# A change to a kernel

A Trainium2 kernel in Tile. Each change is traced through the code before it is run; then its result is given, and at the end why.

## The inputs

From the reference program:

~~~python
D_MODEL = 1024
BATCH = 1
SEQ = 512
DEPTH = 1
DEC_BATCH = 8
DEC_SEQ = 1
PAST_LEN = 2048
PAGE_SIZE = 128
HEAD_DIM = 64
ATTN_Q_HEADS = 8
ATTN_KV_HEADS = 2
ATTN_GROUP = ATTN_Q_HEADS // ATTN_KV_HEADS
WINDOW = 128
HG_HEADS = 4
HG_DK = 128
HG_DV = 128
HG_CHUNK = 64
FFN_DIM = 2816
EPS = 1e-6
ATTN_Q_W = ATTN_Q_HEADS * HEAD_DIM
ATTN_KV_W = ATTN_KV_HEADS * HEAD_DIM
HG_K_W = HG_HEADS * HG_DK
HG_V_W = HG_HEADS * HG_DV
SPLIT_SIZES = (ATTN_Q_W, ATTN_KV_W, ATTN_KV_W, HG_K_W, HG_K_W, HG_V_W, HG_V_W, D_MODEL, D_MODEL)
IN_WIDTH = sum(SPLIT_SIZES)
kernel_name = "hybrid_swa_hgrn2_macaron_step"
_drawn_inputs = setup_inputs
def setup_inputs(seed: int = 0) -> dict:
    key = jax.random.key(seed)
    ks = jax.random.split(key, 32)
    f32 = jnp.float32
    def nrm(k, shape, scale):
        return jax.random.normal(k, shape, f32) * scale
    def gain(k, shape):
        return 1.0 + 0.05 * jax.random.normal(k, shape, f32)
    D, F = D_MODEL, FFN_DIM
    return {
        "x_prompt": nrm(ks[0], (BATCH, SEQ, D), 1.0),
        "x_sample": nrm(ks[1], (DEC_BATCH, DEC_SEQ, D), 1.0),
        "cache_k": nrm(ks[2], (DEPTH, DEC_BATCH, WINDOW, ATTN_KV_HEADS, HEAD_DIM), 1.0),
        "cache_v": nrm(ks[3], (DEPTH, DEC_BATCH, WINDOW, ATTN_KV_HEADS, HEAD_DIM), 1.0),
        "state_hgrn": nrm(ks[4], (DEPTH, DEC_BATCH, HG_HEADS, HG_DK, HG_DV), 0.5),
        "norm_ffn1_pre": gain(ks[5], (DEPTH, D)),
        "norm_ffn1_post": gain(ks[6], (DEPTH, D)),
        "w_ffn1_gate": nrm(ks[7], (DEPTH, D, F), D ** -0.5),
        "w_ffn1_up": nrm(ks[8], (DEPTH, D, F), D ** -0.5),
        "w_ffn1_down": nrm(ks[9], (DEPTH, F, D), F ** -0.5),
        "norm_mix_pre": gain(ks[10], (DEPTH, D)),
        "norm_mix_post": gain(ks[11], (DEPTH, D)),
        "w_in": nrm(ks[12], (DEPTH, D, IN_WIDTH), D ** -0.5),
        "attn_sinks": nrm(ks[13], (DEPTH, ATTN_Q_HEADS), 0.5),
        "hgrn_lb_logits": nrm(ks[14], (DEPTH + 1, HG_K_W), 0.1),
        "hgrn_norm": gain(ks[15], (DEPTH, HG_DV)),
        "w_attn_out": nrm(ks[16], (DEPTH, ATTN_Q_W, D), ATTN_Q_W ** -0.5),
        "w_hgrn_out": nrm(ks[17], (DEPTH, HG_V_W, D), HG_V_W ** -0.5),
        "w_out": nrm(ks[18], (DEPTH, D, D), D ** -0.5),
        "norm_ffn2_pre": gain(ks[19], (DEPTH, D)),
        "norm_ffn2_post": gain(ks[20], (DEPTH, D)),
        "w_ffn2_gate": nrm(ks[21], (DEPTH, D, F), D ** -0.5),
        "w_ffn2_up": nrm(ks[22], (DEPTH, D, F), D ** -0.5),
        "w_ffn2_down": nrm(ks[23], (DEPTH, F, D), F ** -0.5),
    }
def setup_inputs(seed=0):
    import zlib
    import numpy as np
    out = dict(_drawn_inputs(seed))
    spreads = {}
    factors = {'attn_sinks': 8.0, 'norm_ffn2_post': 3.686}
    for name, (base, spread) in spreads.items():
        noise = np.random.default_rng([zlib.crc32(name.encode()), seed]).standard_normal(out[name].shape)
        drawn = base * np.exp(spread * noise) if base else spread * noise
        out[name] = __import__('jax').numpy.asarray(drawn.astype(out[name].dtype))
    for name, factor in factors.items():
        out[name] = (out[name] * factor).astype(out[name].dtype)
    return out
~~~

## The kernel

This version passes the check below. Parts that the changes do not touch are left out, as marked.

~~~python
from contextlib import ExitStack
import concourse.bass as bass
import concourse.tile as tile
from concourse import mybir
from concourse.masks import make_identity
from concourse._compat import with_exitstack
F32 = mybir.dt.float32
F32R = mybir.dt.float32r
BF16 = mybir.dt.bfloat16
U8 = mybir.dt.uint8
AF = mybir.ActivationFunctionType
ALU = mybir.AluOpType
AX = mybir.AxisListType
TABLES = {AF.Ln: "natural_log_exp_and_others", AF.Exp: "natural_log_exp_and_others", AF.Silu: "silu_and_others",
          AF.Sigmoid: "sigmoid_and_others"}
P = 128
D = 1024
KT = D // P
FFN = 2816
SEQ = 512
NS = 8
NTOK = SEQ + NS
EPS = 1e-6
HALF = ((0, 256), (256, 264))
HEADS = 4
QH = 8
KVH = 2
HD = 64
NBLK = SEQ // P
NSLOT = 42
BACKLOG = 2500
RESERVE = 2
LOOK = 3
MARGIN = 200
SLACK = 150
RAW_BUFS = 3
TMPS = 6
C_Q, C_K, C_V, C_HQ, C_F, C_I, C_G, C_GA, C_GH = 0, 512, 640, 768, 1280, 1792, 2304, 2816, 3840
class Chunk:
    def __init__(self, srcs, nk, perm=False):
        self.srcs = srcs
        self.perm = perm
        self.raw = {}
        self.nk = nk
        step = (nk + 1) // 2 if nk > 4 else nk
        self.pieces = [(k, min(nk, k + step)) for k in range(0, nk, step)]
        self.hl = []
        self.depth = step
        self.fresh = True
        self.pending = 0
class Clock:
    SIGNAL = 60.0
    def __init__(self):
        self.busy = dict.fromkeys(("pe", "dve", "act", "pool", "dma"), 0.0)
        self.written, self.used = {}, {}
        self.rings = {}
        self.latest = 0.0
    def alloc(self, name, tag, bufs):
        ring = self.rings.setdefault(tag, [])
        ring.append(name)
        floor = self.last_use(ring.pop(0)) if len(ring) > bufs else 0.0
        self.written[name] = {(0, 1 << 30): floor}
        self.used[name] = {}
    def last_use(self, name):
        return max([*self.written.get(name, {}).values(), *self.used.get(name, {}).values()], default=0.0)
    def free_at(self, tag, bufs, n):
        ring = self.rings.get(tag, [])
        k = len(ring) + n - bufs
        return max([self.last_use(m) for m in ring[:max(0, k)]], default=0.0)
    @staticmethod
    def region(ap):
        dims = list(ap.ap)
        row = max(1, dims[0][0])
        lo = ap.offset % row
        return ap.tensor.name, lo, lo + 1 + sum(st * (n - 1) for st, n in dims[1:])
    def ready(self, ap):
        name, lo, hi = self.region(ap)
        return max([t for (a, b), t in self.written.get(name, {}).items() if a < hi and lo < b], default=0.0)
    def run(self, key, ns, outs, ins, tail=0.0):
        start = self.busy[key]
        for ap in ins:
            start = max(start, self.ready(ap) + self.SIGNAL)
        for ap in outs:
            name, lo, hi = self.region(ap)
            start = max(start, self.ready(ap))
            start = max([start] + [t + self.SIGNAL for (a, b), t in self.used.get(name, {}).items() if a < hi and lo < b])
        end = start + ns
        self.busy[key] = end
        for ap in ins:
            name, lo, hi = self.region(ap)
            u = self.used.setdefault(name, {})
            u[lo, hi] = max(u.get((lo, hi), 0.0), end)
        for ap in outs:
            name, lo, hi = self.region(ap)
            w = self.written.setdefault(name, {})
            for k in [k for k in w if lo <= k[0] and k[1] <= hi]:
                del w[k]
            w[lo, hi] = end + tail
        self.latest = max(self.latest, end + tail)
        return end
def is_ap(v):
    return hasattr(v, "ap") and hasattr(v, "tensor")
class Timed:
    def __init__(self, clock, eng, key, fixed, rate):
        self.clock, self.eng, self.key, self.fixed, self.rate = clock, eng, key, fixed, rate
    def __getattr__(self, op):
        fn = getattr(self.eng, op)
        def call(*args, **kw):
            r = fn(*args, **kw)
            aps = [v for v in args if is_ap(v)]
            out = kw.get("out", aps[0] if aps else None)
            ins = [v for v in (*aps, *kw.values()) if is_ap(v) and v is not out and v is not kw.get("accum_out")]
            outs = [v for v in (out, kw.get("accum_out")) if v is not None]
            n = 1
            for d in (ins[0] if op == "tensor_reduce" else out).shape[1:]:
                n *= d
            self.clock.run(self.key, self.fixed + self.rate * n, outs, ins)
            return r
        return call
class TimedPE:
    def __init__(self, clock, eng):
        self.clock, self.eng = clock, eng
    def matmul(self, out, w, x, **kw):
        self.eng.matmul(out, w, x, **kw)
        n = 1
        for d in x.shape[1:]:
            n *= d
        m = w.shape[1]
        if x.dtype == F32:
            t = max(n * 1.7, 3.33 * m if n * 4 < m * 3 else 0.0)
        elif x.dtype == F32R and n < 256:
            t = 213
        else:
            t = n / 2.4 + 3
        self.clock.run("pe", t, [out], [w, x])
    def transpose(self, out, x, ident):
        self.eng.transpose(out, x, ident)
        self.clock.run("pe", 113 if x.shape[0] > 64 else 60, [out], [x])
class TimedDMA:
    def __init__(self, clock, eng):
        self.clock, self.eng = clock, eng
    def dma_start(self, out, src):
        self.eng.dma_start(out, src)
        n = 4
        for d in out.shape:
            n *= d
        self.clock.run("dma", 60 + n / 300.0, [out], [src], 2000.0)
class Clocked:
    def __init__(self, clock, nc):
        self.tensor = TimedPE(clock, nc.tensor)
        self.vector = Timed(clock, nc.vector, "dve", 65, 1.04)
        self.scalar = Timed(clock, nc.scalar, "act", 40, 0.9)
        self.gpsimd = Timed(clock, nc.gpsimd, "pool", 100, 2.2)
        self.sync = TimedDMA(clock, nc.sync)
        self.act_dma = TimedDMA(clock, nc.scalar)
class Net:
    def __init__(self, ctx, tc, a, o):
        self.tc, self.raw_nc, self.a, self.o = tc, tc.nc, a, o
        self.clock = Clock()
        self.nc = Clocked(self.clock, tc.nc)
        pool = lambda n, b, **kw: ctx.enter_context(tc.tile_pool(name=n, bufs=b, **kw))
        self.cp = pool("consts", 1)
        self.sp = pool("slots", 1)
        self.rawp = pool("raw", RAW_BUFS)
        self.tp = pool("tmp", TMPS)
        self.ssp = pool("ssq", 4)
        self.rp = pool("rstd", 2)
        psum = bass.MemoryType.PSUM
        self.accp = pool("acc", 4, space=psum)
        self.mp = pool("misc", 3, space=psum)
        self.hp = pool("hold", 1, space=psum)
        self.free = list(range(NSLOT))
        self.uid = 0
        self.chunks, self.pieces = [], []
        self.dma_at = self.split_at = self.low_at = self.done = 0
        self.ahead = 4
        self.busy = self.clock.busy
        self.side = []
        self.deferred = []
        self.stamp = self.tmps = 0
        self.lows = set()
        self.chain = [None, None]
        self.hready = [0, 0]
        self.table_set = None
    def name(self, s):
        self.uid += 1
        return f"{s}_{self.uid}"
    @property
    def now(self):
        return self.busy["pe"]
    def mark(self):
        return self.clock.latest + MARGIN
    def table(self, name):
        if self.table_set != name:
            self.raw_nc.scalar.preload_act_table_set(name)
            self.table_set = name
            self.clock.run("act", 1283, [], [])
    def act(self, out, src, func, **kw):
        if func in TABLES:
            self.table(TABLES[func])
        self.nc.scalar.activation(out, src, func, **kw)
    def tile(self, pool, shape, dt, tag, bufs):
        t = pool.tile(shape, dt, name=self.name(tag), tag=tag)
        self.clock.alloc(t[:].tensor.name, tag, bufs)
        return t
    def slot(self, dt=F32, shape=(2, NTOK)):
        i = self.free.pop(0)
        t = self.tile(self.sp, [P, 2 * NTOK], dt, f"s{i}", 1)
        n = shape[0] * shape[1] if len(shape) == 2 else shape[0]
        v = t[:, :n]
        if len(shape) == 2:
            v = v.rearrange("p (a b) -> p a b", a=shape[0])
        return Slot(i, t, v)
    def release(self, *slots):
        for s in slots:
            self.free.append(s.i)
    def const(self, shape, dt, name):
        return self.cp.tile(shape, dt, name=name, tag=name)
    def tmp(self, w=264):
        while self.deferred and not self.stamp and min(d[0] for d in self.deferred) <= self.tmps + 1 - TMPS:
            self.flush(True)
        self.tmps += 1
        t = self.tile(self.tp, [P, 264], F32, "t", TMPS)
        return t[:, :w]
    def acc(self):
        return self.tile(self.accp, [P, 512], F32, "acc", 4)
    def misc(self):
        return self.tile(self.mp, [P, 512], F32, "mi", 3)
    def hold(self):
        self.flush_all()
        return self.tile(self.hp, [P, 512], F32, "ho", 1)
    def plan(self, chunk):
        self.chunks.append(chunk)
        for i in range(len(chunk.pieces)):
            self.pieces.append((len(self.chunks) - 1, i))
        return chunk
    def wchunk(self, w, r0, nk, c0, cw=256):
        src = w[r0:r0 + nk * P, c0:c0 + cw].rearrange("(k p) c -> p k c", p=P)
        return self.plan(Chunk([(slice(0, P), slice(0, cw), src)], nk))
    def reorder(self, chunks, order):
        at = [i for i, (ci, _) in enumerate(self.pieces) if self.chunks[ci] in chunks]
        for i, (c, pi) in zip(at, order):
            self.pieces[i] = (self.chunks.index(c), pi)
    def issue_dma(self):
        while self.dma_at < len(self.pieces) and self.dma_at < self.low_at + RAW_BUFS:
            ci, pi = self.pieces[self.dma_at]
            c = self.chunks[ci]
            k0, k1 = c.pieces[pi]
            raw = self.tile(self.rawp, [P, 4, 256], F32, "raw", RAW_BUFS)
            c.raw[pi] = raw
            for ps, cs, src in c.srcs:
                self.nc.sync.dma_start(raw[ps, :k1 - k0, cs], src[:, k0:k1, :])
            self.dma_at += 1
    def split_piece(self):
        nc = self.nc
        ci, pi = self.pieces[self.split_at]
        c = self.chunks[ci]
        k0, k1 = c.pieces[pi]
        raw = c.raw[pi][:, :k1 - k0, :]
        c.hl.append([self.slot(F32R, (k1 - k0, 256)) for _ in (0, 1)])
        hi, lo = (s.v for s in c.hl[pi])
        views = [(hi, lo, raw)]
        if c.perm:
            dst = lambda v, j: v.rearrange("p k (t j d) -> p j k t d", j=2, t=2)[:, j]
            src = lambda v, j: v.rearrange("p k (j t d) -> p j k t d", j=2, t=2)[:, j]
            views = [(dst(hi, j), dst(lo, j), src(raw, j)) for j in (0, 1)]
        for h, l, r in views:
            nc.scalar.copy(h, r)
        def low():
            n = (k1 - k0) * 256
            t = self.clock.ready(hi)
            slow = max(self.busy["pool"], t) + 2.2 * n > max(self.busy["dve"], t) + 1.1 * n
            for h, l, r in views:
                (nc.vector if slow else nc.gpsimd).tensor_tensor(l, r, h.bitcast(F32), ALU.subtract)
            c.pending -= 1
            self.lows.add(at)
            while self.low_at in self.lows:
                self.low_at += 1
            self.issue_dma()
        c.pending += 1
        at = self.split_at
        self.later(low, hi, "dve")
        self.split_at += 1
    def later(self, fn, src, key):
        self.deferred.append((self.stamp or self.tmps, fn, src, key))
    def flush(self, force=False):
        d, self.deferred = self.deferred, []
        kept = []
        for e in d:
            stamp, fn, src, key = e
            if force or self.clock.ready(src) <= max(self.now, self.busy[key]) + SLACK:
                self.stamp = stamp
                fn()
            else:
                kept.append(e)
        self.deferred = kept + self.deferred
        self.stamp = 0
    def flush_all(self):
        while self.deferred:
            self.flush(True)
    def may_split(self):
        want = max([t.slots for t in self.side], default=0)
        if self.split_at >= self.dma_at:
            return False
        ci, pi = self.pieces[self.split_at]
        if self.clock.ready(self.chunks[ci].raw[pi][:]) > max(self.now, self.busy["act"]) + SLACK:
            return False
        return len(self.free) > 3 + want and self.split_at < len(self.pieces) and self.pieces[self.split_at][0] < self.done + self.ahead
    def feed(self):
        if self.may_split():
            self.split_piece()
    def need(self, c, k=None):
        pi = len(c.pieces) - 1 if k is None else k // c.depth
        while len(c.hl) <= pi:
            self.split_piece()
            self.flush_all()
    def retire(self, *cs):
        self.done += len(cs)
        for c in cs:
            for hl in c.hl:
                self.release(*hl)
    def products(self, ps, c, m, k, off, w, rhs):
        nc = self.nc
        wh, wl = (s.v[:, k % c.depth, m * P:(m + 1) * P] for s in c.hl[k // c.depth])
        xh, xl = rhs(k, off, w)
        nc.tensor.matmul(ps, wh, xh, start=(k == 0), stop=False)
        nc.tensor.matmul(ps, wh, xl, start=False, stop=False)
        nc.tensor.matmul(ps, wl, xh, start=False, stop=(k == c.nk - 1))
    def evac(self, fn, ps):
        fn(ps)
    def unit(self, c, m, half, rhs, evac):
# ... lines 332 to 338 left out
        for k in range(c.nk):
            self.products(ps, c, m, k, off, w, rhs)
            if k == 3 and c.nk > 4:
                self.flush()
                self.tick()
# ... lines 344 to 368 left out
    def ensure_h(self, half, k):
        g = self.chain[half]
        while self.hready[half] < min(KT, k):
            if g.over:
                self.flush(True)
            else:
                self.step(g)
    def launch(self, gen, front=False):
        t = Task(gen)
        self.side.insert(0, t) if front else self.side.append(t)
        return t
    def step(self, t):
        self.clock.latest = self.now
        try:
            w = next(t.gen)
            t.slots = 0
            if isinstance(w, Slots):
                t.slots, w = w.n, w.wait
            t.wait = self.mark() if w is None else w
        except StopIteration:
            t.over = True
            if t in self.side:
                self.side.remove(t)
    def behind(self):
        return max(self.busy[k] for k in ("dve", "act", "pool")) > self.now + BACKLOG or self.clock.free_at("mi", 3, 2) > self.now
    def tick(self):
        self.feed()
        for t in list(self.side):
            for _ in range(3):
                if t.over or t.wait > self.now or self.behind():
                    break
                if t.slots and len(self.free) < t.slots + RESERVE:
                    break
                self.step(t)
    def finish(self, *tasks):
        for t in tasks:
            while not t.over:
                self.step(t)
        self.flush_all()
    def setup(self):
        nc, a = self.nc, self.a
# ... lines 410 to 423 left out
    def load_gains(self, names):
        for _ in self.gains_steps(names):
            pass
# ... lines 427 to 445 left out
    def load_nat(self, blocks):
        for i in blocks:
            s, n = self.x_nat[i]
            src = self.a["x_prompt"][0, i * P:(i + 1) * P, :] if i < 4 else self.a["x_sample"][:, 0, :]
            self.nc.sync.dma_start(s.t[:n, :D], src)
    def gain(self, n, k):
        return self.gains[n][:, k:k + 1]
    def mean_rstd(self, ps, out, n):
        self.act(out, ps, AF.Ln, bias=self.eps[:out.shape[0]], scale=1.0 / n)
        self.act(out, out, AF.Exp, scale=-0.5)
    def load_x(self, half):
# ... lines 457 to 461 left out
        rb = self.tile(self.rp, [P, 264], F32, "r", 2)[:, :w]
# ... lines 463 to 465 left out
        for j, i in enumerate(blocks):
            s, n = self.x_nat[i]
            self.act(junk.t[:n, :D], s.t[:n, :D], AF.Square, accum_out=ss[:n, j:j + 1])
        nb = len(blocks)
        self.mean_rstd(ss[:, :nb], ss[:, 4:4 + nb], D)
# ... lines 471 to 493 left out
    def x(self, k):
        return self.xT[k // 2].v[:, k % 2, :]
    def norm_in(self, k, half, gname, r):
        nc = self.nc
        off, w = HALF[half]
        if half == 0:
            self.h[k] = self.slot(F32R)
        hv = self.h[k].v
        hf = self.tmp(w)
        nc.vector.scalar_tensor_tensor(hf, self.x(k)[:, off:off + w], self.gain(gname, k), r, ALU.mult, ALU.mult)
        def done():
            self.hready[half] = k + 1
        self.split_act(hv[:, 0, off:off + w], hv[:, 1, off:off + w], hf, pool=True, done=done)
    def split_act(self, hi, lo, src, pool=False, done=None):
        nc = self.nc
        def low():
            (nc.gpsimd if pool else nc.vector).tensor_tensor(lo, src, hi.bitcast(F32), ALU.subtract)
            if done:
                done()
        def high():
            nc.scalar.copy(hi, src)
            low() if pool else self.later(low, hi, "dve")
        self.later(high, src, "act")
    def h_rhs(self, k, off, w):
        v = self.h[k].v
        return v[:, 0, off:off + w], v[:, 1, off:off + w]
    def sum_sq(self, src, ssd, half):
# ... lines 521 to 524 left out
        if len(parts) < 2:
            t = self.tile(self.ssp, [P, 264], F32, "ss", 4)[:, :w]
            parts.append(t)
            self.act(t, src, AF.Square)
        else:
# ... lines 530 to 534 left out
            else:
                self.later(lambda: nc.vector.tensor_tensor(t, t, sq, ALU.add), sq, "dve")
    def rstd(self, parts, w):
        nc = self.nc
        ps = self.misc()[:, :w]
        for i, t in enumerate(parts):
            nc.tensor.matmul(ps, self.ones[:], t, start=(i == 0), stop=(i == len(parts) - 1))
        r = self.tile(self.rp, [P, 264], F32, "r", 2)[:, :w]
        self.mean_rstd(ps, r, D)
        return r
    def yv(self, k):
        return self.y[k // 2].v[:, k % 2, :]
    def enter(self, half, post, pre):
        self.hready[half] = 0
        if half == 0:
            self.h = [None] * KT
        self.chain[half] = self.launch(self.residual(half, post, pre, self.y, self.yss), front=True)
    def residual(self, half, post, pre, ys, yss):
# ... lines 553 to 555 left out
        yield self.busy["pool"] + 1000
        self.flush_all()
        r = self.rstd(yss[half], w)
        ssd = {}
# ... lines 560 to 574 left out
        yield self.now
        self.flush_all()
        yield self.mark() + 500
        r = self.rstd(ssd[half], w)
# ... lines 579 to 581 left out
    def plan_ffn(self, wg, wu, wd):
        groups = ((0, 3), (3, 7), (7, 11))
        plan = []
        for c0, c1 in groups:
            gu = [(self.wchunk(wg, 0, KT, c * 256), self.wchunk(wu, 0, KT, c * 256)) for c in range(c0, c1)]
            nk = 2 * (c1 - c0)
            dn = [self.wchunk(wd, c0 * 256, nk, c * 256) for c in range(4)]
            plan.append((gu, dn))
        g, u = plan[0][0][0]
        self.reorder((g, u), ((g, 0), (u, 0), (g, 1), (u, 1)))
        return plan
    def run_ffn(self, plan, end):
        self.u = None
        for gi, (gu, dn) in enumerate(plan):
# ... lines 596 to 599 left out
            for c, half in order:
                if gi == 0 and c == 0:
                    self.group([u for m in range(2) for u in self.gate_up(gu[c], m, half, 2 * c + m)], half)
                else:
# ... lines 604 to 613 left out
            last = gi == 2
            self.flush_all()
            if last:
                self.table(TABLES[AF.Ln])
# ... lines 618 to 622 left out
            for c, half in order:
                if last and half == 1 and c == 0:
                    end(0)
                for m in range(2):
# ... lines 627 to 636 left out
        def gate(ps):
            st["s"] = self.tmp(w)
            self.act(st["s"], ps, AF.Silu)
        def up(ps):
            uf = st["s"]
            nc.vector.tensor_tensor(uf, ps, uf, ALU.mult)
            self.split_act(uv[:, 0, off:off + w], uv[:, 1, off:off + w], uf)
        return [(gu[0], m, gate), (gu[1], m, up)]
    def down(self, c, m, half, j, first, last):
        def rhs(k, off, w):
            v = self.u[k].v
            return v[:, 0, off:off + w], v[:, 1, off:off + w]
        self.unit(c, m, half, rhs, lambda ps: self.put_y(ps, half, j, first, last))
    def put_y(self, ps, half, j, first, last):
        nc = self.nc
        off, w = HALF[half]
        y = self.yv(j)[:, off:off + w]
        if first:
            nc.scalar.copy(y, ps)
        else:
            nc.vector.tensor_tensor(y, y, ps, ALU.add)
        if last:
            yss = self.yss
            self.later(lambda: self.sum_sq(y, yss, half), y, "act")
# ... lines 661 to 683 left out
    def __init__(self, gen):
        self.gen, self.wait, self.slots, self.over = gen, 0.0, 0, False
class Slots:
    def __init__(self, n, wait=None):
        self.n, self.wait = n, wait
class Slot:
    def __init__(self, i, t, v):
        self.i, self.t, self.v = i, t, v
class Mix:
    def __init__(self, net):
        self.n = net
        self.nc = net.nc
# ... lines 696 to 746 left out
    def plan(self):
# ... lines 748 to 750 left out
        def win(key, col):
            c[key] = n.wchunk(wi, 0, KT, col)
        hg = (("f", C_F), ("q", C_HQ), ("i", C_I))
        for key, col in hg:
# ... lines 755 to 761 left out
        for key, col in hg:
# ... lines 763 to 778 left out
        self.c = c
    def run(self, end):
        n, c = self.n, self.c
        self.pair = [{k: n.slot(F32, (1040,)) for k in "fqi"}, None]
        def ev(key, mm, half):
            return lambda ps: self.put(key, mm, half, ps)
        def proj(key, half):
            for mm in range(2):
                n.unit(c[key], mm, half, n.h_rhs, ev(key, mm, half))
        def both(*keys):
            for half in (0, 1):
                for k in keys:
                    proj(k, half)
                    if half == 1:
                        n.retire(c[k])
# ... lines 794 to 823 left out
        n.finish(attn, sig)
        n.flush_all()
        for i in range(4):
            for half in (0, 1):
# ... lines 828 to 837 left out
        n.finish(recur, gates)
        n.flush_all()
        n.table(TABLES[AF.Ln])
        n.ahead = 4
# ... lines 842 to 850 left out
        n.yss = {}
        n.flush_all()
        for half in (0, 1):
            if half:
# ... lines 855 to 863 left out
    def m_rhs(self, k, off, w):
        v = self.m[k].v
        return v[:, 0, off:off + w], v[:, 1, off:off + w]
    def put(self, key, m, half, ps):
        nc = self.nc
        off, w = HALF[half]
        if key[0] in "fqi" and len(key) == 2:
            self.put_pair(self.pair[int(key[1])][key[0]].v, m, half, ps)
        elif key == "kv":
            nc.scalar.copy(self.kv.v[:, m, off:off + w], ps)
        elif key.startswith("aq"):
            nc.scalar.copy(self.aq[int(key[2])].v[:, m, off:off + w], ps)
        elif key.startswith("ga"):
            nc.scalar.copy(self.ga[int(key[2])].v[:, m, off:off + w], ps)
        elif key.startswith("gh"):
            nc.scalar.copy(self.gh[int(key[2])].v[:, m, off:off + w], ps)
        else:
            self.put_pair(self.g[int(key[1])].v, m, half, ps)
    def put_pair(self, dst, m, half, ps):
        nc = self.nc
        nc.scalar.copy(dst[:, m * SEQ + half * 256:m * SEQ + half * 256 + 256], ps[:, :256])
        if half:
            nc.vector.tensor_copy(dst[:, 2 * SEQ + m * NS:2 * SEQ + (m + 1) * NS], ps[:, 256:264])
    def parts(self, src):
        return lambda k, off, w: (src[k].v[:, 0, off:off + w], src[k].v[:, 1, off:off + w])
    def attn_unit(self, i, m, half):
        off, w = HALF[half]
        ga = self.ga[i].v[:, m, off:off + w]
        self.n.unit(self.c[f"ao{i}"], m, half, self.parts(self.oa),
                    lambda ps: self.nc.vector.tensor_tensor(ga, ps, ga, ALU.mult))
    def hgrn_unit(self, i, m, half):
        n, nc = self.n, self.nc
        off, w = HALF[half]
        ga, gh = (g[i].v[:, m, off:off + w] for g in (self.ga, self.gh))
        mv = self.m[2 * i + m].v
        def evac(ps):
            t = n.tmp(w)
            nc.vector.tensor_tensor(t, ps, gh, ALU.mult)
            nc.vector.tensor_tensor(t, t, ga, ALU.add)
            n.split_act(mv[:, 0, off:off + w], mv[:, 1, off:off + w], t, pool=True)
        n.unit(self.c[f"ho{i}"], m, half, self.parts(self.oh), evac)
    def sigmoids(self, slots):
        for s in slots:
            v = s.v.rearrange("p a b -> p (a b)")
            self.n.act(v, v, AF.Sigmoid)
            yield
    def recurrence(self):
        yield from self.hgrn(0)
        while "pair1" not in self.done:
            yield self.n.now + 1
        yield from self.hgrn(1)
        yield from self.sample_hgrn()
        self.done.add("o")
    def attend(self):
        yield Slots(4)
        yield from self.attention()
        yield Slots(3)
        yield from self.sample_attention()
    def hgrn(self, p):
# ... lines 923 to 961 left out
        A = As.v[:, :1024].rearrange("p (h b d) -> p h b d", h=2, b=NBLK)
# ... lines 963 to 965 left out
        def make(h, zv, full=False):
            nb = 1024 // h if full else 512 // h
            C, K, Q, Z = (view(v, nb) for v in (c, k, q, zv))
            L, R = slice(0, h), slice(h, 2 * h)
            if h == 1 and not full:
                nc.gpsimd.tensor_copy(Z[:, :, L], K[:, :, L])
            else:
# ... lines 973 to 981 left out
        def level(l, left, right):
            for m in range(2):
                ps = n.misc()
                for b in range(NBLK):
                    nc.tensor.matmul(ps[:, b * P:(b + 1) * P], blk(left, m, b), blk(right, m, b), start=True, stop=True)
                nc.vector.copy_predicated(A[:, m], self.lmask[:, l:l + 1, :].to_broadcast([P, NBLK, P]),
                                          ps[:, :].rearrange("p (b d) -> p b d", b=NBLK))
# ... lines 989 to 1052 left out
                    mm(ps[:, t], vn[:, m, 2], x1[:, m, 1], start=False, stop=False)
                mm(ps[:, t], vn[:, m, 2 + j], A[:, m, 2 + j], start=False, stop=True)
            ov = os.v[:, m * SEQ:(m + 1) * SEQ]
            nc.scalar.copy(ov, ps)
            sq = zz[0].v[:, m * SEQ:(m + 1) * SEQ]
            n.act(sq, ps, AF.Square)
            yield
        for m in range(2):
            ps = n.misc()
            sq = zz[0].v[:, m * SEQ:(m + 1) * SEQ]
            nc.tensor.matmul(ps, n.ones[:], sq, start=True, stop=True)
            r = zz[1].v[:, m * SEQ:(m + 1) * SEQ]
            n.mean_rstd(ps, r, P)
            ov = os.v[:, m * SEQ:(m + 1) * SEQ]
            nc.vector.scalar_tensor_tensor(ov, ov, n.gain("hgrn_norm", 0), r, ALU.mult, ALU.mult)
            yield
        n.release(vs, As, xs, x1s, *zz)
    def attention(self):
        n, nc = self.n, self.nc
        kT, vT = self.kv.v[:, 0, :], self.kv.v[:, 1, :]
        pslots = [n.slot(F32, (1040,)) for _ in range(3)]
        vs = n.slot(F32, (1040,))
        vn = vs.v[:, :512].rearrange("p (b d) -> p b d", b=NBLK)
        knew = vs.v[:, 512:640]
        self.new = n.const([NS, 2, P], F32, "new_kv")
        ps = n.misc()
        for b in range(NBLK):
            nc.tensor.transpose(ps[:, b * P:(b + 1) * P], vT[:, b * P:(b + 1) * P], n.ident[:])
        nc.scalar.copy(vs.v[:, :512], ps)
        ps = n.misc()
        nc.tensor.transpose(ps[:, :P], kT[:, 3 * P:4 * P], n.ident[:])
        nc.tensor.transpose(ps[:NS, P:2 * P], kT[:, SEQ:], n.ident[:])
        nc.tensor.transpose(ps[:NS, 2 * P:3 * P], vT[:, SEQ:], n.ident[:])
        nc.scalar.copy(knew, ps[:, :P])
        nc.vector.tensor_copy(self.new[:].rearrange("p j d -> p (j d)"), ps[:NS, P:3 * P])
        flat = lambda t: t.rearrange("o w h d -> (o w) (h d)")
        nc.sync.dma_start(flat(n.o[2][0]), knew)
        nc.sync.dma_start(flat(n.o[3][0]), vn[:, 3, :])
        for j in (0, 1):
            src = n.a["cache_k" if j == 0 else "cache_v"][0].rearrange("s w h d -> s w (h d)")
            dst = n.o[5 + j][0].rearrange("s w h d -> s w (h d)")
            nc.sync.dma_start(dst[:, :P - 1, :], src[:, 1:, :])
            nc.sync.dma_start(dst[:, P - 1, :], self.new[:, j, :])
        yield
        self.oa = []
        bufs = [pslots[j // 2].v[:, (j % 2) * 512:(j % 2) * 512 + 512] for j in range(6)]
        pbuf, tbuf = bufs[:3], bufs[3:]
        small = [n.const([P, 10], F32, f"asm{j}") for j in range(4)]
        items = [(t, b) for t in range(4) for b in range(NBLK)]
        st = {}
        def scores(i):
            t, b = items[i]
            qT = self.aq[t // 2].v[:, t % 2, :]
            sm = small[i % 4]
            w, k0 = (256, (b - 1) * P) if b else (P, 0)
            pv = [n.misc()[:, :w] for _ in (0, 1)]
            for e in range(2):
                nc.tensor.matmul(pv[e], self.identb[:], self.amask[:, 256 - w:], start=True, stop=False)
            for e in range(2):
                r = slice(e * HD, (e + 1) * HD)
                nc.tensor.matmul(pv[e], qT[r, b * P:(b + 1) * P], kT[r, k0:k0 + w], start=False, stop=True)
            for e in range(2):
                nc.vector.tensor_reduce(sm[:, e:e + 1], pv[e], AX.X, ALU.max)
            sk = lambda s: s[:].rearrange("p (e t) -> p t e", e=2)[:, t, :]
            nc.vector.scalar_tensor_tensor(sm[:, 2:4], sm[:, 0:2], -HD ** -0.5, sk(self.nsink), ALU.mult, ALU.min)
            nc.vector.tensor_tensor(sm[:, 4:6], sm[:, 2:4], sk(self.sink), ALU.add)
            pb = pbuf[i % 3][:, :2 * w].rearrange("p (e w) -> p e w", e=2)
            for e in range(2):
                n.act(pb[:, e, :], pv[e], AF.Exp, bias=sm[:, 2 + e:3 + e], scale=HD ** -0.5,
                                     accum_out=sm[:, 6 + e:7 + e])
            n.act(sm[:, 4:6], sm[:, 4:6], AF.Exp)
            st[i] = (pb, w, sm)
        def normalise(i):
            pb, w, sm = st[i]
            nc.vector.tensor_tensor(sm[:, 6:8], sm[:, 6:8], sm[:, 4:6], ALU.add)
            nc.vector.reciprocal(sm[:, 8:10], sm[:, 6:8])
            for e in range(2):
                nc.vector.tensor_scalar(pb[:, e, :], pb[:, e, :], sm[:, 8 + e:9 + e], None, ALU.mult)
        def transpose(i):
            pb, w, sm = st[i]
            ps = n.misc()
            nj = w // P
            for e in range(2):
                for j in range(nj):
                    o = (e * nj + j) * P
                    nc.tensor.transpose(ps[:, o:o + P], pb[:, e, j * P:(j + 1) * P], n.ident[:])
            nc.scalar.copy(tbuf[i % 3][:, :2 * w], ps[:, :2 * w])
        def values(i):
            t, b = items[i]
            _, w, _ = st[i]
            nj = w // P
            if b == 0:
                self.ops = n.hold()
            for e in range(2):
                for j in range(nj):
                    o = (e * nj + j) * P
                    kb = b - nj + 1 + j
                    nc.tensor.matmul(self.ops[e * HD:(e + 1) * HD, b * P:(b + 1) * P], vn[:, kb, e * HD:(e + 1) * HD],
                                     tbuf[i % 3][:, o:o + P], start=(j == 0), stop=(j == nj - 1))
            if b == NBLK - 1:
                s = n.slot(F32R)
                self.oa.append(s)
                n.split_act(s.v[:, 0, :SEQ], s.v[:, 1, :SEQ], self.ops[:])
            del st[i]
        N = len(items)
        for i in range(N + 4):
            if 0 <= i - 4 < N:
                values(i - 4)
            if 0 <= i - 2 < N:
                transpose(i - 2)
            if 0 <= i - 1 < N:
                normalise(i - 1)
            ready = n.mark()
            if i < N:
                scores(i)
            yield ready
        self.qb = n.const([P, NS, QH], F32, "qbd")
        nc.gpsimd.memset(self.qb[:], 0.0)
        for t in range(4):
            for e in range(2):
                r = slice(e * HD, (e + 1) * HD)
                nc.gpsimd.tensor_copy(self.qb[r, :, t + 4 * e], self.aq[t // 2].v[r, t % 2, SEQ:])
        n.release(vs, self.kv, *self.aq, *pslots)
    def sample_attention(self):
        n, nc = self.n, self.nc
        nat, kts, vsl = (n.slot(F32, (1040,)) for _ in range(3))
        pl = nat
        v3 = lambda s: s.v[:, :1024].rearrange("p (s d) -> p s d", s=NS)
        Kn, KT_, Vn = v3(nat), v3(kts), v3(vsl)
        for j, dst in ((0, Kn), (1, Vn)):
            src = n.a["cache_k" if j == 0 else "cache_v"][0].rearrange("s w h d -> w s (h d)")
            nc.act_dma.dma_start(dst[:P - 1], src[1:])
            nc.act_dma.dma_start(dst[P - 1:P], self.new[:, j, :])
        yield n.now + 7000
        for g in range(2):
            ps = n.misc()
            for s in range(4):
                nc.tensor.transpose(ps[:, s * P:(s + 1) * P], Kn[:, 4 * g + s, :], n.ident[:])
            nc.scalar.copy(KT_[:, 4 * g:4 * g + 4].rearrange("p s d -> p (s d)"), ps)
            yield
        Pv = v3(pl)[:NS]
        sm = n.const([QH, 4, NS], F32, "ssm")
        banks = []
        for g in range(2):
            ps = n.misc()
            banks.append(ps)
            for s in range(4):
                nc.tensor.matmul(ps[:QH, s * P:(s + 1) * P], self.qb[:, 4 * g + s, :], KT_[:, 4 * g + s, :], start=True, stop=True)
            p3 = ps[:QH, :].rearrange("p (s d) -> p s d", s=4)
            gs = slice(4 * g, 4 * g + 4)
            nc.vector.tensor_reduce(sm[:, 0, gs], p3, AX.X, ALU.max)
            nc.vector.tensor_scalar(sm[:, 1, gs], sm[:, 0, gs], -HD ** -0.5, self.sinkc[:, 1:2], ALU.mult, ALU.min)
            nc.vector.scalar_tensor_tensor(Pv[:, gs, :], p3, HD ** -0.5, sm[:, 1, gs].unsqueeze(2).to_broadcast([QH, 4, P]),
                                           ALU.mult, ALU.add)
            yield
        fl = pl.v[:NS, :1024]
        n.act(fl, fl, AF.Exp)
        n.act(sm[:, 2, :], sm[:, 1, :], AF.Exp, bias=self.sinkc[:, 0:1])
        nc.vector.tensor_reduce(sm[:, 3, :], Pv, AX.X, ALU.add)
        nc.vector.tensor_tensor(sm[:, 3, :], sm[:, 3, :], sm[:, 2, :], ALU.add)
        nc.vector.reciprocal(sm[:, 0, :], sm[:, 3, :])
        yield
        nc.vector.tensor_tensor(Pv, Pv, sm[:, 0, :].unsqueeze(2).to_broadcast([QH, NS, P]), ALU.mult)
        yield
        ps = n.misc()
        for s in range(NS):
            nc.tensor.transpose(ps[:, s * QH:(s + 1) * QH], Pv[:, s, :], n.ident[:QH, :QH])
        pt = n.const([P, NS * QH], F32, "spt")
        nc.vector.tensor_copy(pt[:], ps[:, :NS * QH])
        yield
        ps = n.misc()
        for s in range(NS):
            nc.tensor.matmul(ps[:, s * QH:(s + 1) * QH], Vn[:, s, :], pt[:, s * QH:(s + 1) * QH], start=True, stop=True)
        o3 = ps[:, :NS * QH].rearrange("p (s h) -> p h s", s=NS)
        of = n.const([P, 4, NS], F32, "osf")
        for e in range(2):
            r = slice(e * HD, (e + 1) * HD)
            nc.vector.tensor_copy(of[r], o3[r, 4 * e:4 * e + 4, :])
        for t in range(4):
            n.split_act(self.oa[t].v[:, 0, SEQ:], self.oa[t].v[:, 1, SEQ:], of[:, t, :])
        yield
        n.release(nat, kts, vsl)
    def sample_hgrn(self):
        n, nc, a = self.n, self.nc, self.n.a
        k, q, f, v = (self.smp[:, j] for j in range(4))
        sel, vr = n.slot(F32R, (1040,)), n.slot(F32R, (1040,))
        st = [n.slot(F32, (1040,)) for _ in range(2)]
        self.S0 = [st[j // 2].v[:, (j % 2) * 512:(j % 2) * 512 + 512].rearrange("p (h d) -> p h d", h=HEADS) for j in range(4)]
        load = lambda s: nc.act_dma.dma_start(self.S0[s % 4], a["state_hgrn"][0, s].rearrange("h k v -> k h v"))
        for s in range(2):
            load(s)
        selv = sel.v[:16, :1024].rearrange("p (s m) -> p s m", s=NS)
        nc.vector.tensor_tensor(selv, n.ident[:16, 0:8].unsqueeze(2).to_broadcast([16, NS, P]),
                                n.ident[:16, 8:16].unsqueeze(2).to_broadcast([16, NS, P]), ALU.add)
        vhl = n.const([P, HEADS, 2, NS], F32R, "vhl")
        n.split_act(vhl[:, :, 0, :], vhl[:, :, 1, :], v)
        qz = n.const([P, NS, NS * HEADS], F32, "qz")
        nc.gpsimd.memset(qz[:], 0.0)
        for s in range(NS):
            nc.gpsimd.tensor_copy(qz[:, s, HEADS * s:HEADS * (s + 1)], q[:, :, s])
        yield
        ps = n.misc()
        for h in range(HEADS):
            nc.tensor.transpose(ps[:16, h * P:(h + 1) * P], vhl[:, h].rearrange("p a s -> p (a s)").bitcast(F32), n.ident[:])
        vrv = vr.v[:16, :512]
        nc.scalar.copy(vrv, ps[:16, :])
        yield
        so = n.hold()
        bc = lambda t, s: t[:, :, s:s + 1].to_broadcast([P, HEADS, P])
        kvs = n.slot(F32, (1040,))
        for s in range(NS + 2):
            if s < NS:
                S0 = self.S0[s % 4]
                nc.gpsimd.tensor_tensor(S0, S0, bc(f, s), ALU.mult)
                ps = n.misc()
                nc.tensor.matmul(ps, selv[:, s, :], vrv, start=True, stop=True)
                kv = kvs.v[:, (s % 2) * 512:(s % 2) * 512 + 512].rearrange("p (h d) -> p h d", h=HEADS)
                nc.vector.tensor_tensor(kv, ps[:, :].rearrange("p (h d) -> p h d", h=HEADS), bc(k, s), ALU.mult)
                nc.vector.tensor_tensor(S0, S0, kv, ALU.add)
                nc.sync.dma_start(n.o[7][0, s].rearrange("h k v -> k h v"), S0)
            if s >= 2:
                rhs = self.S0[(s - 2) % 4].rearrange("p h d -> p (h d)")
                nc.tensor.matmul(so[:32, :], qz[:, s - 2, :], rhs, start=(s == 2), stop=(s == NS + 1))
            if s + 2 < NS:
                load(s + 2)
            yield
        on = kvs.v[:32, :512]
        nc.vector.tensor_copy(on, so[:32, :])
        yield
        ps = n.misc()
        for h in range(HEADS):
            nc.tensor.transpose(ps[:, h * 32:(h + 1) * 32], on[:, h * P:(h + 1) * P], n.ident[:32, :32])
        w = HEADS * NS
        ot = n.const([P, 3, w], F32, "ost")
        for h in range(HEADS):
            src = ps[:, h * 32:(h + 1) * 32].rearrange("p (s h) -> p h s", h=HEADS)[:, h, :]
            nc.vector.tensor_copy(ot[:, 0, h * NS:(h + 1) * NS], src)
        nc.vector.tensor_tensor(ot[:, 1, :], ot[:, 0, :], ot[:, 0, :], ALU.mult)
        yield
        ps = n.misc()
        nc.tensor.matmul(ps[:, :w], n.ones[:], ot[:, 1, :], start=True, stop=True)
        n.mean_rstd(ps[:, :w], ot[:, 2, :], P)
        for p in range(2):
            c = slice(16 * p, 16 * p + 16)
            nc.vector.scalar_tensor_tensor(self.o[p].v[:, 1024:1040], ot[:, 0, c], n.gain("hgrn_norm", 0), ot[:, 2, c],
                                           ALU.mult, ALU.mult)
        yield
        n.release(sel, vr, kvs, *st)
    def finish(self):
        n, nc = self.n, self.nc
        while "o" not in self.done:
            yield n.now + 1
        self.oh = []
        for p in range(2):
            g, o = self.g[p].v, self.o[p].v
            sg = n.slot(F32, (1040,))
            n.act(sg.v, g, AF.Sigmoid)
            nc.vector.tensor_tensor(g, g, sg.v, ALU.mult)
            yield
            nc.vector.tensor_tensor(o, o, g, ALU.mult)
            n.release(sg)
            yield
            for m in range(2):
                s = n.slot(F32R)
                self.oh.append(s)
                for src, d in ((o[:, m * SEQ:(m + 1) * SEQ], slice(0, SEQ)),
                               (o[:, 2 * SEQ + m * NS:2 * SEQ + (m + 1) * NS], slice(SEQ, NTOK))):
                    n.split_act(s.v[:, 0, d], s.v[:, 1, d], src)
                yield
            n.release(self.g[p], self.o[p])
        for i in range(4):
            while len(self.gh) <= i or not self.gh_done(i):
                yield n.now + 1
            yield from self.sigmoids(self.gh[i:i + 1])
    def gh_done(self, i):
        return self.n.done > self.n.chunks.index(self.c[f"gh{i}"])
@with_exitstack
def hybrid_step(ctx, tc, a, o):
    ctx.enter_context(tc.manual_schedule())
    n = Net(ctx, tc, a, o)
    mix = Mix(n)
    w = {k: a[k][0] for k in ("w_ffn1_gate", "w_ffn1_up", "w_ffn1_down", "w_ffn2_gate", "w_ffn2_up", "w_ffn2_down")}
    n.setup()
    ffn1 = n.plan_ffn(w["w_ffn1_gate"], w["w_ffn1_up"], w["w_ffn1_down"])
    mix.plan()
    ffn2 = n.plan_ffn(w["w_ffn2_gate"], w["w_ffn2_up"], w["w_ffn2_down"])
    n.issue_dma()
    n.load_nat((2, 3, 4))
    n.xT = [n.slot() for _ in range(4)]
    n.h = [None] * KT
    for half in (0, 1):
        n.chain[half] = n.launch(n.load_x(half))
    n.later_setup = mix.setup()
    n.run_ffn(ffn1, lambda half: n.enter(half, "norm_ffn1_post", "norm_mix_pre"))
    mix.run(lambda half: n.enter(half, "norm_mix_post", "norm_ffn2_pre"))
    tail = []
    n.run_ffn(ffn2, lambda half: tail.append(n.launch(n.finish_half(half, n.y, n.yss))))
    n.finish(*tail)
_INS = ["x_prompt", "x_sample", "cache_k", "cache_v", "state_hgrn", "norm_ffn1_pre", "norm_ffn1_post", "w_ffn1_gate",
        "w_ffn1_up", "w_ffn1_down", "norm_mix_pre", "norm_mix_post", "w_in", "attn_sinks", "hgrn_lb_logits",
        "hgrn_norm", "w_attn_out", "w_hgrn_out", "w_out", "norm_ffn2_pre", "norm_ffn2_post", "w_ffn2_gate",
        "w_ffn2_up", "w_ffn2_down"]
_OUTS = [(1, SEQ, D), (NS, 1, D), (1, 1, P, KVH, HD), (1, 1, P, KVH, HD), (1, 1, HEADS, P, P), (1, NS, P, KVH, HD),
         (1, NS, P, KVH, HD), (1, NS, HEADS, P, P)]
def kernel(**inputs):
    import numpy as np
    import concourse.bacc as bacc
    from concourse.bass_utils import run_bass_kernel_spmd
    nc = bacc.Bacc("TRN2", target_bir_lowering=False, num_devices=1)
    arrays, a = {}, {}
    for name in _INS:
        arrays[f"in_{name}_dram"] = np.ascontiguousarray(inputs[name])
        a[name] = nc.dram_tensor(f"in_{name}_dram", inputs[name].shape, F32, kind="ExternalInput").ap()
    o = [nc.dram_tensor(f"out_{i}_dram", s, F32, kind="ExternalOutput").ap() for i, s in enumerate(_OUTS)]
    with tile.TileContext(nc) as tc:
        hybrid_step(tc, a, o)
    r = run_bass_kernel_spmd(nc, [arrays], core_ids=[0])
    return tuple(r.results[0][f"out_{i}_dram"] for i in range(len(_OUTS)))
~~~

## The check

Each version is built for the chip and then run in the instruction-level simulator with its race detector on. The run must end, and the outputs must be finite and agree with the reference within bounds. A version can fail by a data race, a semaphore race, a deadlock, NaN or inf, wrong values, a read of memory that it has not written, or a refusal by the build. The simulator fills memory that was never written with NaN and refuses most reads of bytes that still belong to an earlier tile. Tile gives a tile its slot at its first write; tiles of one tag take their slots in the order in which the code first writes them, while other ready work may be reordered; a deadlock over slots is found when the kernel is built.

## Change 1, to the kernel above

~~~diff
--- before.py
+++ after.py
@@ -114,7 +114,12 @@
             n = 1
             for d in (ins[0] if op == "tensor_reduce" else out).shape[1:]:
                 n *= d
-            self.clock.run(self.key, self.fixed + self.rate * n, outs, ins)
+            ns = self.fixed + self.rate * n
+            if self.key == "dve" and op == "tensor_scalar":
+                ns = 180 + 0.26 * n
+            elif op == "scalar_tensor_tensor" or "accum_out" in kw:
+                ns += 65 if self.key == "dve" else 93
+            self.clock.run(self.key, ns, outs, ins)
             return r
         return call
 class TimedPE:
~~~

### Trace

1. The diff has one hunk, in `Timed.call`. The expression passed to `clock.run` becomes a local `ns`. For key "dve" and op `tensor_scalar` it is `180 + 0.26 * n`. Otherwise, for `scalar_tensor_tensor` or a call with `accum_out`, it gains 65 (dve) or 93 (any other key). No tile, tag, bank, shape, index, operand or dtype is edited. What it touches indirectly is `busy`, `written`, `used` and `latest`, hence the order of issue.

2. Are the new names legal Python? `n` is the integer product, and `self.key` is set in `__init__`, so `__getattr__` is not reached for it. `kw` is the dict of the call and `op` is the closure argument. `r = fn(*args, **kw)` still runs first with unchanged arguments. The name `ns` shadows nothing in `call`.

3. Sizes of the shifts. `normalise`, w = 256: 65 + 1.04*256 = 331 becomes 180 + 66.6 = 247, twice per item. Its w = 128 case goes from 198 to 213. The `tensor_scalar` of `sample_attention` has n = 4, so 69 becomes 181. The `scores` Exp with `accum_out` at 256 goes from 270 to 363, and `norm_in` from 331 to 396. All stay positive and finite, so clocks still advance.

4. Who consumes the clock? `flush`, `may_split`, `behind`, `tick`, the low half's `slow` choice, and the yielded waits. The choice `(nc.vector if slow else nc.gpsimd).tensor_tensor(l, r, h.bitcast(F32), ...)` may flip. All three operands are SBUF tiles (`raw` and two slots), so either engine may take them; GpSimd meets no PSUM there. `split_act` picks its low engine by the fixed `pool` argument, not by time.

5. Does any real wait depend on the estimate? Instructions go through the same builders, and the semaphores are derived from tile accesses, none written by hand. `SIGNAL` and `free_at` place nothing on the chip. A wrong estimate therefore costs idle time, provided the issue order stays a valid program.

6. Can a deferred reader lose its `tmp`? Tag "t" has 6 buffers. An entry stamped s is forced when `min(...) <= self.tmps + 1 - TMPS`: with s = 10, that is before `tmps` goes from 15 to 16, the allocation that would replace number 10. Inside a flush `self.stamp` keeps the original stamp for the nested low. This guard counts allocations and never reads the clock.

7. PSUM: `self.ops` is read by a deferred `high` and then `low`. The next `hold()` calls `flush_all` first, which loops until nothing is deferred, the low included. The 4 + 3 + 1 banks fill the 8 exactly, as before. In `scores(i)` two misc banks are consumed within the same step; `sample_attention` also finishes each bank's reads in the step that allocates it. An interleaved task cannot displace a bank between its write and its printed read.

8. Can a weight piece be multiplied before its low half exists? `need` calls `split_piece` and `flush_all` when the piece is absent. If `feed` had split it early, its low could still be pending; whether `unit` tests `pending` is in left-out lines. This question exists at any clock values, and the printed lines show no new path.

9. Slots: can `self.free.pop(0)` meet an empty list? `tick` holds a task until `len(self.free) >= t.slots + RESERVE`, and `may_split` asks for more than 3 + want. The mix `finish` task takes `sg` and the `oh` slots, and `attention` takes `oa`, without a declared count in printed lines. Timing moves of about 100 ns per operation could shift a prefetch by a unit; whether the margin of 42 slots ever closes depends on left-out planning. It stays a residual build risk, not a finding.

10. Released slots with deferred readers: `n.release(self.g[p], self.o[p])` follows deferred splits of `o`. The list is FIFO (`append`, `pop(0)`), so a returned slot goes behind all other free ones, and entries issue once ready within SLACK. This is the riskiest timing reliance, as no stamp covers slots. `o` was last written by a DVE multiply two yields earlier, which this hunk does not reprice.

11. Ordering between tasks: `recurrence` waits for "pair1", `finish` for "o", sigmoids for `gh_done`. These are program facts, not times. In `attention` the issue order values(i-4), transpose(i-2), normalise(i-1), scores(i) is fixed: at i = 0 scores only, at i = 4 all four, at i = 19 only values(15). The 3-deep buffers `pbuf` and `tbuf` hold regardless of when steps run.

12. Weighing: only estimates change, and data hazards are covered by tracked accesses plus the count-based guard. The riskiest new access is a deferred read of a released slot, narrowed by `self.free.append(s.i)` behind a FIFO pop; slot exhaustion comes second. Neither is shown to occur, so a pass is forecast.

Verdict before the run: it passes the check (chance of passing: 88 in 100).

### Result

The version produced NaN or inf.

~~~text
NonfiniteError: mi_910_7906 has 4096 nan elements, 50%
~~~

## Trying a fix

The message names a `misc` bank, tag "mi", with 4096 NaNs, 50%, so 8192 elements were read. In `sample_hgrn`, `nc.scalar.copy(vrv, ps[:16, :])` reads 16*512 = 8192. Rows 0-7 hold `vhl`'s high parts and rows 8-15 its low ones, so an unwritten low gives 8*512 = 4096. `split_act` only queues `high`, which queues `low`; the single `yield` before the transposes promises neither, and the first forced flush, in `hold()`, comes later. Both `ns` branches move the `flush` readiness test; the message does not single one out. A repair must issue both before the transposes, independently of the clock, so `flush_all` goes after that `yield`; the repricing stays. The same slip appears in `finish`, which releases `self.o[p]` while queued splits may still read it.

~~~diff
--- before.py
+++ after.py
@@ -1257,4 +1257,5 @@
             nc.gpsimd.tensor_copy(qz[:, s, HEADS * s:HEADS * (s + 1)], q[:, :, s])
         yield
+        n.flush_all()
         ps = n.misc()
         for h in range(HEADS):
@@ -1325,4 +1326,5 @@
                     n.split_act(s.v[:, 0, d], s.v[:, 1, d], src)
                 yield
+            n.flush_all()
             n.release(self.g[p], self.o[p])
         for i in range(4):
~~~

`flush_all` loops until the nested `low` is issued too, so both halves of `vhl` precede their transposes in program order, and tracked accesses supply the waits. In `finish` the splits precede the release. No tile, bank or slot is added to either generator. Forced calls can move weight pieces and thereby the later order; another estimate-dependent reader in left-out lines, or slot exhaustion, could still show. Existing steps already force flushes this way, so a pass is likely. Chance of passing: 87 in 100.

The patched version passed the check.

The passing run confirms the patched version as a whole, repricing kept; it was not run on a chip. The flush in `sample_hgrn` cures the fault. It gives up some freedom of issue, since `flush_all` also forces unrelated deferred work out before its estimated time. The second flush, before `n.release(self.g[p], self.o[p])`, was never run alone, so neither its need nor its effect is proven. The "first forced flush, in `hold()`" is the first in `sample_hgrn`'s own printed lines; another task may flush during the `yield`.

## Why change 1 failed

The decisive rule is that dependencies come from the history of accesses already issued: a read issued before its write is not held for it. The task's resume time, `mark()`, covers instructions already issued, not deferred ones, so before the change only favourable clock values protected these lines. A chip would transpose stale `vhl` bytes and put them through `vrv` into the sample states and outputs.

The trace in hindsight. Step 5 went wrong: "A wrong estimate therefore costs idle time, provided the issue order stays a valid program" left its own condition untested. Step 12 repeated it as "data hazards are covered by tracked accesses". Tracking orders accesses in issue order, so a late writer becomes a write after the read. No step visited `vhl` in `sample_hgrn`. Step 6 checked deferred readers of `tmp`, step 7 those of `hold`, step 10 those of slots; a deferred writer with a direct reader in the next task step was raised only for weight pieces in step 8.

Printed lines showed it: `split_act` with two nested `later` calls, a bare `yield`, then `nc.tensor.transpose`. `step` resets `latest` to `now`, and `tick` resumes by `t.wait > self.now`, with no look at `deferred`.

Step 7 closes with "An interleaved task cannot displace a bank between its write and its printed read" and passes over `hold`: `self.ops` and `so` share the single `hold` buffer and are both written across yields, and no printed line keeps their tasks apart, so a deadlock over that slot, found at the build, was left unexamined. Step 10 puts the write of `o` "two yields earlier"; it is one yield before the splits of the first `m`, two before those of the second and three before the release. Its released-slot risk for `o` is closed in the patched version by the second flush, though no run showed a failure from it.

To carry over. When a change can move the issue of deferred instructions, as a change to a cost model does here, list every deferred write and check that it is issued before its first reader whatever the estimates say. A forced flush between the two is one way. Check also that every deferred read is issued before its slot is reused. Count nested deferrals: a single `flush`, forced or not, issues only the outer one, so a flush that must cover both has to repeat until the nested one is issued too.
